# A change to a kernel

A Trainium2 kernel in Tile. Each change is traced through the code before it is run; then its result is given, and at the end why.

## The inputs

From the reference program:

~~~python
D_MODEL = 1024
BATCH = 1
SEQ = 2048
DEPTH = 1
N_MIXERS = 4
MIXER_WIDTH = D_MODEL // 4
D_MIX = N_MIXERS * MIXER_WIDTH
SGU_HEADS = 4
SGU_CHUNK = 128
S5_GROUP = 16
S5_GROUPS = MIXER_WIDTH // S5_GROUP
S5_STATE = 64
S5_DT_MIN = 1e-3
S5_DT_MAX = 1e-1
LRU_HEADS = 4
LRU_CONV = 4
LRU_C = 8.0
FOX_HEADS = 4
FOX_HEAD_DIM = MIXER_WIDTH // FOX_HEADS
ATTN_BLOCK = 128
D_FF = 4 * D_MODEL
RMS_EPS = 1e-6
D_IN_PROJ = 8 * MIXER_WIDTH + FOX_HEADS
kernel_name = "hybrid_parallel_heads_sgu_s5_rglru_fox"
_first_inputs = setup_inputs
_narrow_inputs = setup_inputs
~~~

The reference program's inputs, by name, type and shape:

~~~text
x: float32 [1, 2048, 1024]
norm1_g: float32 [1, 1024]
w_in: float32 [1, 1024, 2052]
sgu_norm_g: float32 [1, 256]
sgu_w: float32 [1, 4, 128, 128]
sgu_b: float32 [1, 4, 128]
s5_lambda_re: float32 [1, 16, 64]
s5_lambda_im: float32 [1, 16, 64]
s5_log_dt: float32 [1, 16]
s5_b_re: float32 [1, 16, 64, 16]
s5_b_im: float32 [1, 16, 64, 16]
s5_c_re: float32 [1, 16, 16, 64]
s5_c_im: float32 [1, 16, 16, 64]
s5_d: float32 [1, 256]
s5_glu_w: float32 [1, 256, 256]
s5_glu_b: float32 [1, 256]
lru_conv_w: float32 [1, 4, 256]
lru_conv_b: float32 [1, 256]
lru_wa: float32 [1, 4, 64, 64]
lru_ba: float32 [1, 4, 64]
lru_wx: float32 [1, 4, 64, 64]
lru_bx: float32 [1, 4, 64]
lru_lambda: float32 [1, 256]
fox_fgate_b: float32 [1, 4]
mix_norm_g: float32 [1, 1024]
w_out: float32 [1, 1024, 1024]
norm2_g: float32 [1, 1024]
w_mlp_in: float32 [1, 1024, 4096]
w_mlp_out: float32 [1, 4096, 1024]
final_g: float32 [1024]
~~~

## The kernel

This version passes the check below. Parts that the changes do not touch are left out, as marked.

~~~python
from contextlib import ExitStack
import concourse.bass as bass
import concourse.tile as tile
from concourse import mybir
F32 = mybir.dt.float32
F32R = mybir.dt.float32r
BF16 = mybir.dt.bfloat16
I32 = mybir.dt.int32
AF = mybir.ActivationFunctionType
ALU = mybir.AluOpType
AX = mybir.AxisListType
PSUM = bass.MemoryType.PSUM
DRAM = bass.MemoryType.DRAM
# ... lines 14 to 24 stand in the diff
    v.tensor_scalar(out=t.bitcast(I32), in0=m.bitcast(I32), scalar1=1, scalar2=None, op0=ALU.logical_shift_right)
    v.tensor_scalar(out=y.bitcast(I32), in0=t.bitcast(I32), scalar1=-1, scalar2=0x5F3759DF, op0=MUL, op1=ADD)
    for i in range(3):
        e.tensor_tensor(out=t, in0=y, in1=y, op=MUL)
        o = out if i == 2 else y
        if e is v:
            v.scalar_tensor_tensor(out=t, in0=t, scalar=-0.5, in1=m, op0=MUL, op1=MUL)
            v.scalar_tensor_tensor(out=o, in0=t, scalar=1.5, in1=y, op0=ADD, op1=MUL)
        else:
            e.tensor_tensor(out=t, in0=t, in1=m, op=MUL)
            e.tensor_scalar(out=t, in0=t, scalar1=-0.5, scalar2=1.5, op0=MUL, op1=ADD)
            e.tensor_tensor(out=o, in0=t, in1=y, op=MUL)
def behind(tc, eng):
    ins = next(i for i in reversed(tc.nc.cur_bb.bb.instructions) if i.engine == eng)
    return tc.issue_after(ins)
def transpose(nc, out, in_, ident):
    nc.tensor.transpose(out=out, in_=in_, identity=ident)
def split(nc, hi, lo, src, eng=None):
    nc.scalar.copy(out=hi, in_=src)
    if eng is not None:
        eng.tensor_tensor(out=lo, in0=src, in1=hi.bitcast(F32), op=SUB)
        return
    nc.vector.tensor_tensor(out=lo, in0=src, in1=hi.bitcast(F32), op=SUB)
def transpose_split(nc, ps, ident, h_tiles, g_col, hiT, loT, ncol=8):
    for k in range(ncol):
        pt = ps.tile([128, 512], F32, tag="tp", name="tp")
        for j, h in enumerate(h_tiles):
            transpose(nc, out=pt[:, j * 128:(j + 1) * 128], in_=h[:, k * 128:(k + 1) * 128], ident=ident)
        nc.scalar.activation(out=hiT[:, k, :], in_=pt, func=AF.Copy, scale=g_col[:, k:k + 1])
        nc.vector.scalar_tensor_tensor(out=loT[:, k, :], in0=pt, scalar=g_col[:, k:k + 1],
                                       in1=hiT[:, k, :].bitcast(F32), op0=MUL, op1=SUB)
        yield
class Small:
    def __init__(self, nc, pool, shape, nm):
        self.nc, self.pool, self.shape, self.nm, self.n = nc, pool, list(shape), nm, 0
    def t(self, dt=F32):
        self.n += 1
        nm = f"{self.nm}{self.n}"
        return self.pool.tile(self.shape, dt, tag=nm, name=nm)
    def tt(self, a, b, op, out=None):
        out = self.t() if out is None else out
        self.nc.vector.tensor_tensor(out=out, in0=a, in1=b, op=op)
        return out
    def ts(self, a, s1, op0, s2=None, op1=None, out=None):
        out = self.t() if out is None else out
        if op1 is None:
            self.nc.vector.tensor_scalar(out=out, in0=a, scalar1=s1, scalar2=None, op0=op0)
        else:
            self.nc.vector.tensor_scalar(out=out, in0=a, scalar1=s1, scalar2=s2, op0=op0, op1=op1)
        return out
    def stt(self, a, s, b, op0, op1, out=None):
        out = self.t() if out is None else out
        self.nc.vector.scalar_tensor_tensor(out=out, in0=a, scalar=s, in1=b, op0=op0, op1=op1)
        return out
    def exp(self, x):
        MAGIC = 12582912.0
        xc = self.ts(x, -87.0, MAX, 88.0, ALU.min)
        n = self.ts(xc, 1.4426950408889634, MUL, MAGIC, ADD)
        self.ts(n, -MAGIC, ADD, out=n)
        r = self.stt(n, -0.693359375, xc, MUL, ADD)
        self.stt(n, 2.12194440e-4, r, MUL, ADD, out=r)
        p = self.ts(r, 1.0 / 5040, MUL)
        for c in (1.0 / 720, 1.0 / 120, 1.0 / 24, 1.0 / 6, 0.5):
            self.stt(p, c, r, ADD, MUL, out=p)
        self.stt(p, 1.0, r, ADD, MUL, out=p)
        e2 = self.t(I32)
        self.nc.vector.tensor_scalar(out=e2, in0=n, scalar1=127.0, scalar2=8388608.0, op0=ADD, op1=MUL)
        self.stt(p, 1.0, e2.bitcast(F32), ADD, MUL, out=p)
        return self.stt(x, -87.0, p, ALU.is_ge, MUL, out=p)
    def softplus_neg(self, x):
        nx = self.ts(x, -1.0, MUL)
        e = self.exp(self.tt(x, nx, ALU.min))
        d = self.ts(e, 2.0, ADD)
        self.nc.vector.reciprocal(out=d, in_=d)
        s = self.tt(e, d, MUL)
        s2 = self.tt(s, s, MUL)
# ... lines 101 to 103 left out
        self.stt(p, 1.0, s, ADD, MUL, out=p)
        self.ts(p, 2.0, MUL, out=p)
        return self.stt(nx, 0.0, p, MAX, ADD, out=p)
    def cos_sin(self, th):
# ... lines 108 to 116 left out
        self.tt(c0, w, ADD, out=c0)
# ... lines 118 to 123 left out
    def cmul(self, a, b):
# ... lines 125 to 127 left out
        self.tt(ar, br, MUL, out=re)
        self.tt(ai, bi, MUL, out=t)
        self.tt(re, t, SUB, out=re)
        self.tt(ar, bi, MUL, out=im)
        self.tt(ai, br, MUL, out=t)
        self.tt(im, t, ADD, out=im)
        return re, im
    def unit(self, a):
        q = self.tt(a[0], a[0], MUL)
        t = self.tt(a[1], a[1], MUL)
        self.tt(q, t, ADD, out=q)
        self.ts(q, -0.5, MUL, 1.5, ADD, out=q)
        return self.tt(a[0], q, MUL), self.tt(a[1], q, MUL)
def row_bcast(nc, pool, src, n, nm):
    t = pool.tile([128, n], F32, tag=nm, name=nm)
    nc.sync.dma_start(out=t, in_=src.partition_broadcast(128))
    return t
def col(nc, pool, src, n, nm):
    t = pool.tile([128, n], F32, tag=nm, name=nm)
    nc.sync.dma_start(out=t, in_=src.rearrange("(k p) -> p k", p=128), allow_slow_non_contiguous=True)
    return t
class Clock:
    def __init__(self):
        self.t, self.last, self.later, self.fill, self.rate, self.due = 0.0, 0.0, [], iter(()), 0.0, 0.0
    def after(self, dt, fn, *a):
        self.later.append((self.t + dt, fn, a))
    def set_fill(self, gen, rate):
        self.fill, self.rate, self.due = gen, rate, 0.0
    def add(self, dt):
        self.t += dt
        if self.t - self.last >= 1.2:
            self.tick()
    def tick(self):
        dt, self.last = self.t - self.last, self.t
        while True:
            ready = [e for e in self.later if e[0] <= self.t]
# ... lines 164 to 166 left out
            self.later.remove(e)
# ... lines 168 to 172 left out
    def flush(self):
        while self.later:
            n = len(self.later)
            self.t += 1.3
            self.tick()
    def run_fill(self, until):
        for _ in self.fill:
            self.t += 1.28
            self.last = self.t
# ... lines 182 to 190 left out
    def tile(self, shape, dt, tag, name):
        return self.pool.tile(shape, dt, tag=self.tag, name=name)
# ... lines 193 to 201 left out
def z_phase(tc, cst, A, S, T, ck, right, s5ps, setup, rows, stage, forget):
    nc = tc.nc
    D = 1024
# ... lines 205 to 208 left out
    with ExitStack() as es:
        mine = ExitStack()
        P = lambda n, b, **k: es.enter_context(tc.tile_pool(name=n, bufs=b, reuse_waits="tile", **k))
        R = lambda n, b, **k: mine.enter_context(tc.tile_pool(name=n, bufs=b, reuse_waits="tile", side="right", **k))
# ... lines 213 to 215 left out
        sm = P("z_sm", 2)
# ... lines 217 to 222 left out
        xp = early.enter_context(tc.tile_pool(name="z_x", bufs=4, reuse_waits="tile", side="right"))
# ... lines 224 to 228 left out
        def consts_c():
# ... lines 230 to 244 left out
            for b in range(2):
                for e in range(2):
                    for gi, nm in enumerate(("lru_wa", "lru_wx")):
                        nc.sync.dma_start(out=wg[e * 64:(e + 1) * 64, gi, b, e * 64:(e + 1) * 64], in_=A[nm][0, 2 * b + e])
# ... lines 249 to 270 left out
        def quiet(fn, engines):
            with ExitStack() as e:
                for eng in engines:
                    e.enter_context(behind(tc, eng))
                return fn()
        def load(nm, shared=False, after=None):
            return quiet(lambda: load_(nm, shared), AFTER if after is None else after)
        def load_(nm, shared):
            n = sum(c for _, c in COLS[nm])
            kper = 512 // n if n <= 256 else 1
            res = []
            for i, k0 in enumerate(range(0, 8, kper)):
# ... lines 283 to 293 left out
                for c0, c in COLS[nm]:
# ... lines 295 to 297 left out
                for j in range(kper):
                    g = g1[:, k0 + j:k0 + j + 1]
                    nc.scalar.activation(out=wh[:, j, :], in_=raw[:, j, :], func=AF.Copy, scale=g)
# ... lines 301 to 309 left out
        def prep(qi, groups=(4,)):
# ... lines 311 to 313 left out
            ss = sm.tile([128, 4], F32, tag="ss", name="ss")
            rs = sm.tile([128, 4], F32, tag="rs", name="rs")
            for n, batch in enumerate(groups):
                j0 = sum(groups[:n])
                xs = {}
                for j in range(j0, j0 + batch):
                    xt = xp.tile([128, D], F32, tag="x", name="x")
                    nc.sync.dma_start(out=xt, in_=A["x"][0, qi * 512 + j * 128:qi * 512 + (j + 1) * 128, :])
                    jk = mp.tile([128, D], BF16, tag="jk", name="jk")
                    nc.scalar.activation(out=jk, in_=xt, func=AF.Square, accum_out=ss[:, j:j + 1])
                    xs[j] = xt
                    yield
                rsqrt_(nc, sm, rs[:, j0:j0 + batch], ss[:, j0:j0 + batch], 1.0 / D, "n1")
                for j in range(j0, j0 + batch):
                    nc.vector.tensor_scalar(out=xs[j], in0=xs[j], scalar1=rs[:, j:j + 1], scalar2=None, op0=MUL)
# ... lines 329 to 365 left out
        def conv(qi, b, pz):
# ... lines 367 to 372 left out
            tail = sm.tile([128, 3], F32, tag=f"ct{b}", name=f"ct{b}")
# ... lines 374 to 382 left out
        def mix_c1(qi, b, xc):
            gs = []
            for gi, bias in ((0, K["ba"]), (1, K["bx"])):
# ... lines 386 to 388 left out
                nc.scalar.activation(out=g, in_=pg, func=AF.Tanh, scale=0.5, bias=bias[:, b:b + 1])
                gs.append(g)
            r, i = gs
            nc.scalar.activation(out=r, in_=r, func=AF.Tanh, scale=K["s2"][:, b:b + 1], bias=K["s2"][:, b:b + 1])
# ... lines 393 to 398 left out
            nc.scalar.activation(out=sq, in_=r, func=AF.Sqrt, scale=-1.0)
# ... lines 400 to 406 left out
            ht = sm.tile([128, 1], F32, tag=f"ht{b}", name=f"ht{b}")
# ... lines 408 to 410 left out
        def scale_rows(qi, c0, y, nm):
            ss = sm.tile([128, 4], F32, tag=nm + "ss", name=nm + "ss")
            rs = sm.tile([128, 4], F32, tag=nm + "rs", name=nm + "rs")
            for j in range(4):
                jk = mpa.tile([128, 256], BF16, tag="jka", name="jka")
                nc.scalar.activation(out=jk, in_=y[:, j, :], func=AF.Square, accum_out=ss[:, j:j + 1])
            rsqrt_(nc, sm, rs, ss, 1.0 / 256, nm, nc.gpsimd)
            for j in range(4):
                nc.gpsimd.tensor_scalar(out=y[:, j, :], in0=y[:, j, :], scalar1=rs[:, j:j + 1], scalar2=1.0,
# ... lines 420 to 437 left out
        def use(qi, nm, ws):
            hT = hTs[qi]
            tsl = slice(qi * 512, (qi + 1) * 512)
            if nm == "cx":
# ... lines 442 to 447 left out
            elif nm in ("q", "k"):
                qk = 0 if nm == "q" else 1
                sc = 0.125 if nm == "q" else 1.0
                for b in range(2):
# ... lines 452 to 454 left out
                    nc.scalar.activation(out=hi, in_=pz, func=AF.Copy, scale=sc)
# ... lines 456 to 458 left out
            elif nm == "gb":
                gg = st.tile([128, 2, 512], F32, tag="gg", name="gg").rearrange("p j (k f) -> p (j k) f", f=256)
                state["gg", qi] = gg
                for j in range(4):
# ... lines 463 to 466 left out
                    r0 = qi * 512 + j * 128
                    nc.scalar.dma_start(out=S["zb"][r0:r0 + 128, :], in_=zb)
            elif nm == "uv":
                uvs = mpa.tile([128, 4, 512], F32, tag="uvs", name="uvs")
                ss = sm.tile([128, 4], F32, tag="ass", name="ass")
                rs = sm.tile([128, 4], F32, tag="ars", name="ars")
                for j in range(4):
                    pz = mm_tok(hT, j, ws)
                    nc.scalar.activation(out=uvs[:, j, :], in_=pz, func=AF.Gelu_apprx_tanh)
                    jk = mpa.tile([128, 256], BF16, tag="jka", name="jka")
                    nc.scalar.activation(out=jk, in_=uvs[:, j, 256:], func=AF.Square, accum_out=ss[:, j:j + 1])
                rsqrt_(nc, sm, rs, ss, 1.0 / 256, "na")
                for j in range(4):
                    nc.vector.scalar_tensor_tensor(out=uvs[:, j, 256:], in0=uvs[:, j, 256:], scalar=rs[:, j:j + 1],
# ... lines 481 to 483 left out
            else:
                for j in range(4):
# ... lines 486 to 494 left out
                    r0 = qi * 512 + j * 128
                    nc.gpsimd.dma_start(out=S["v"][r0:r0 + 128], in_=vt.bitcast(F32))
        def open_stage():
            mine.close()
            rp.clear()
            pools = [right.enter_context(tc.tile_pool(name=n, bufs=b, reuse_waits="tile", side="right"))
# ... lines 501 to 532 left out
        for qi in range(4):
# ... lines 534 to 537 left out
            if qi == 3:
                early.close()
                state["zs"] = rows(right.enter_context(tc.tile_pool(name="b_z", bufs=1, reuse_waits="tile")))
# ... lines 541 to 560 left out
J = 8
# ... lines 562 to 565 left out
def s5_setup(tc, cst, A, D5, r8_all, pool, ps):
# ... lines 567 to 570 left out
    T = lambda shape, nm, dt=F32: pool.tile(shape, dt, tag=nm, name=nm)
# ... lines 572 to 580 left out
    for half in range(NPR // NP):
        p0 = half * NP
# ... lines 583 to 606 left out
        mag = m.exp(m.tt(pre, dt, MUL))
        e1 = m.cos_sin(m.tt(pim, dt, MUL))
        a1 = m.tt(mag, e1[0], MUL), m.tt(mag, e1[1], MUL)
        nr = m.ts(a1[0], -1.0, ADD)
        den = m.tt(pre, pre, MUL)
        den = m.tt(den, m.tt(pim, pim, MUL), ADD)
        v.reciprocal(out=den, in_=den)
        fr = m.tt(m.tt(m.tt(nr, pre, MUL), m.tt(a1[1], pim, MUL), ADD), den, MUL)
        fi = m.tt(m.tt(m.tt(a1[1], pre, MUL), m.tt(nr, pim, MUL), SUB), den, MUL)
        a2 = m.cmul(a1, a1)
        a4 = m.cmul(a2, a2)
        r2 = m.tt(mag, mag, MUL)
        r4 = m.tt(r2, r2, MUL)
        m.tt(r4, r4, MUL, out=r8_all[:, prs])
# ... lines 621 to 721 left out
def s5_stage(tc, cst, A, D5, r8_all, zs, ys, pools, ps, T=2048):
# ... lines 723 to 726 left out
    NC = T // J
    CB = NC // 128
# ... lines 729 to 749 left out
    def part_u(zgs):
        us = []
        for two in range(2):
            pu = ps.tile([128, NC], F32, tag="m", name="pu")
# ... lines 754 to 756 left out
            u = wk.tile([128, NC], F32, tag=f"u{two}", name=f"u{two}")
# ... lines 758 to 760 left out
    def part_a(pr, Gt, Wt, Ct, Tt, us):
        cos, sin = Tt[:, 0, :NC], Tt[:, 1, :NC]
        pS = ps.tile([128, 2, NC], F32, tag="m", name="pS")
# ... lines 764 to 767 left out
        t = [w1.tile([128, NC], F32, tag=f"r{i}", name=f"r{i}") for i in range(4)]
# ... lines 769 to 774 left out
        r8 = r8_all[:, pr:pr + 1].to_broadcast([128, NC])
        q = [w1.tile([128, NC], F32, tag=f"q{i}", name=f"q{i}") for i in range(2)]
        for i in range(2):
            v.tensor_tensor_scan(out=q[i], data0=r8, data1=t[2 * i], initial=0.0, op0=MUL, op1=ADD)
        Sr = w1.tile([128, NC + 1], F32, tag="Sr", name="Sr", bufs=2)
        Si = w1.tile([128, NC + 1], F32, tag="Si", name="Si", bufs=2)
# ... lines 781 to 827 left out
    ss = big.tile([128, CB * J], F32, tag="bss", name="bss")
    rs = big.tile([128, CB * J], F32, tag="brs", name="brs")
# ... lines 830 to 843 left out
    for n in range(CB * J // JG):
# ... lines 845 to 853 left out
        nc.scalar.activation(out=gt, in_=gt, func=AF.Tanh, scale=0.5)
# ... lines 855 to 857 left out
        for j in range(JG):
            nc.scalar.activation(out=y[:, j, :], in_=gt[:, j, :], func=AF.Square, accum_out=ss[:, n * JG + j:n * JG + j + 1])
        rsqrt_(nc, big, rs[:, csl], ss[:, csl], 1.0 / 256, "nb")
        for j in range(JG):
            gp.tensor_scalar(out=gt[:, j, :], in0=gt[:, j, :], scalar1=rs[:, n * JG + j:n * JG + j + 1], scalar2=1.0,
# ... lines 863 to 868 left out
class Att:
    def __init__(self, tc, cst, S, es, ck, T=2048, H=4):
        self.tc, self.nc, self.cst, self.S, self.ck, self.T, self.H = tc, tc.nc, cst, S, ck, T, H
        self.PB, self.stored, self.left = PB, set(), len(ORDER)
        self.idle = False
        P = lambda n, b, **k: es.enter_context(tc.tile_pool(name=n, bufs=b, reuse_waits="tile", **k))
# ... lines 875 to 879 left out
        self.sm = P("a_sm", 12)
# ... lines 881 to 884 left out
    def load(self, G, h, eng=None):
        nc, S = self.nc, self.S
        eng = eng or nc.sync
        qt, ks, ngc = [], [], []
        for s in range(2):
            q = self.hd.tile([128, 512], F32R, tag=f"q{s}", name=f"q{s}", bufs=2)
            src = S["qk"][0, h, s, :, G * 512:(G + 1) * 512].rearrange("(o p) t -> o p t", o=1)
            eng.dma_start(out=q.bitcast(F32), in_=src.to_broadcast([2, 64, 512]))
            qt.append(q)
        for c in range(0, G + 1, 2):
# ... lines 895 to 897 left out
            eng.dma_start(out=k[:, :w].bitcast(F32), in_=S["qk"][1, h, :, :, sl].rearrange("s p t -> (s p) t"))
            n = self.hd.tile([128, 1024], F32, tag="ngc", name="ngc")
            eng.dma_start(out=n[:, :w], in_=S["negc"][h, sl].partition_broadcast(128))
# ... lines 901 to 913 left out
    def scores(self, units, us):
# ... lines 915 to 917 left out
        for n, (G, h) in enumerate(units):
            qt, ks, ngc = nxt
            u = us[n]
            ls = self.sm.tile([128, 4, 4], F32, tag="ls", name="ls", bufs=8)
            u["ls"], u["P"] = ls, {}
            for j in range(4):
                mx = self.sm.tile([128, 6], F32, tag="mx", name="mx")
                nm = 0
# ... lines 926 to 928 left out
                for c in range(G + 1):
# ... lines 930 to 938 left out
                    for a, b, t in parts:
                        nc.vector.tensor_tensor_reduce(out=p[:, a:b], in0=s_[:, a:b], in1=cq if t is None else t[:, a:b],
                                                       scale=1.0, scalar=-3.0e38, op0=ADD, op1=MAX,
                                                       accum_out=mx[:, nm:nm + 1])
                        nm += 1
                    if c == G:
                        ng = self.sm.tile([128, 1], F32, tag="ng", name="ng")
                        nc.vector.tensor_reduce(out=ng, in_=mx[:, :nm], axis=AX.X, op=MAX, negate=True)
                        for c2 in range(G + 1):
                            w2 = 512 if c2 < G else (j + 1) * 128
                            pc = u["P"][j, c2]
                            nc.scalar.activation(out=pc[:, :w2], in_=pc[:, :w2], func=AF.Exp, bias=ng,
                                                 accum_out=ls[:, j, c2:c2 + 1])
# ... lines 952 to 955 left out
                    self.made += 1
# ... lines 957 to 971 left out
    def value(self, n, u, G, h, kk, parts, yo):
# ... lines 973 to 982 left out
        if kk == nk - 1:
            ob = self.op.tile([128, 512], F32, tag="ob", name="ob", bufs=2)
            nc.scalar.copy(out=ob, in_=o)
            rl = self.sm.tile([128, 4, 1], F32, tag="rl", name="rl", bufs=3)
            lt = self.sm.tile([128, 4, 1], F32, tag="lt", name="lt", bufs=3)
# ... lines 988 to 998 left out
    def store(self, G, yo):
        nc, sm = self.nc, self.sm
        ss = sm.tile([128, 4], F32, tag="ss", name="ss", bufs=2)
        rs = sm.tile([128, 4], F32, tag="rs", name="rs", bufs=2)
        for j in range(4):
            jk = self.op.tile([128, self.H * 64], BF16, tag="jk", name="jk")
            nc.scalar.activation(out=jk, in_=yo[:, j], func=AF.Square, accum_out=ss[:, j:j + 1])
        rsqrt_(nc, sm, rs, ss, 1.0 / 256, "nd")
        for j in range(4):
            nc.gpsimd.tensor_scalar(out=yo[:, j], in0=yo[:, j], scalar1=rs[:, j:j + 1], scalar2=1.0, op0=MUL, op1=MUL)
# ... lines 1009 to 1014 left out
    def run(self, rates):
        self.rates = rates
        H, LAG = self.H, 2
        units = [(G, h) for G in ORDER for h in range(H)]
        us = [dict() for _ in units]
        self.made = gone = 0
# ... lines 1021 to 1024 left out
        for n, (G, h) in enumerate(units):
# ... lines 1026 to 1035 left out
            for kk in range(4 * G + 4):
# ... lines 1037 to 1039 left out
                for _ in range(2):
                    if self.made - gone < self.PB - 2 and next(sc, self) is self:
# ... lines 1042 to 1079 left out
def wout_weights(tc, cst, A, ks, wp, raws, ws):
    nc = tc.nc
    def parts(k, raw):
        g = cst["gm"][:, k:k + 1]
        wh, wl = ws[k]
        nc.scalar.activation(out=wh, in_=raw, func=AF.Copy, scale=g)
# ... lines 1086 to 1103 left out
def wout_jobs(tc, cst, ws, S, x, tiles, pools, ps_t, ps_o, ready, late):
    nc = tc.nc
    yp, tp, xp = pools
    ys, got, jobs, todo, half = {}, {}, [], list(tiles), []
    def row(a, t):
        return a[t * 128:(t + 1) * 128, :]
    def choose():
        for t in half:
            if ready(t):
                half.remove(t)
                jobs.append((t, range(6, 8), None))
                return True
        if todo:
# ... lines 1117 to 1119 left out
            else:
                half.append(t)
# ... lines 1122 to 1124 left out
    def fetch(n):
        tt, ks, _ = jobs[n]
        y = yp.tile([128, 1024], F32, tag="y", name="y")
        nc.sync.dma_start(out=y[:, :len(ks) * 128], in_=S["ys"][tt * 128:(tt + 1) * 128, ks[0] * 128:(ks[-1] + 1) * 128])
# ... lines 1129 to 1139 left out
    def start(n):
        while n >= len(jobs):
# ... lines 1142 to 1144 left out
                    yield
            elif half:
                yield
            else:
                return
        for i in range(0, len(jobs[n][1]), 4):
            if (n, i) not in got:
                turn(n, i)
                yield
    yield from start(0)
    n = 0
    while n < len(jobs):
        tt, ks, src = jobs[n]
        xp.append(xp.pop(0))
        xt = xp[-1].tile([128, 1024], F32, tag="x", name="x")
        if src is not None:
            nc.sync.dma_start(out=xt, in_=src)
        m = n + 1
        if late and n >= N0:
            yield from late.pop(0)
        if choose():
            fetch(m)
        for f in range(2):
            nsl = slice(f * 512, (f + 1) * 512)
            po = ps_o()
            for i, k in enumerate(ks):
                if f == 1 and i % 4 == 0 and m in ys and (m, i) not in got and i < len(jobs[m][1]):
                    turn(m, i)
                hi, lo = got[n, i]
                wh, wl = ws[k]
                nc.tensor.matmul(po, lhsT=hi, rhs=wh[:, nsl], start=(i == 0), stop=False)
                nc.tensor.matmul(po, lhsT=hi, rhs=wl[:, nsl], start=False, stop=False)
                nc.tensor.matmul(po, lhsT=lo, rhs=wh[:, nsl], start=False, stop=(i == len(ks) - 1))
                if i == len(ks) - 1 and src is None:
                    nc.scalar.copy(out=xt[:, nsl], in_=po)
                elif i == len(ks) - 1:
                    nc.vector.tensor_tensor(out=xt[:, nsl], in0=po, in1=xt[:, nsl], op=ADD)
                if i % 2:
                    yield
        if src is None:
            nc.gpsimd.dma_start(out=S["x1"][tt], in_=xt, accum_op=ADD)
        else:
            nc.gpsimd.dma_start(out=S["x1"][tt], in_=xt)
        n = m
        yield from start(n)
FIRST = {
    1: (((0, 0), (1, 1), -1), ((0, 0), (1, 1), 1), (((0, 0), 1), ((1, 1), -1))),
    2: (((1, 0), (1, 1), 1), ((0, 0), None, 1), (((1, 0), 1), ((1, 1), -1))),
    3: (((0, 0), None, 1), ((0, 1), (1, 1), -1), (((0, 1), 1), ((1, 1), -1))),
    4: (((1, 1), None, 1), ((1, 0), (0, 0), -1), (((0, 0), -1), ((1, 0), 1))),
    5: (((0, 0), (0, 1), 1), ((1, 1), None, 1), (((0, 0), -1), ((0, 1), 1))),
    6: (((1, 0), (0, 0), 1), ((0, 0), (0, 1), 1), (((1, 1), 1),)),
    7: (((0, 1), (1, 1), 1), ((1, 0), (1, 1), 1), (((0, 0), 1),)),
}
SECOND = {
    1: (((0, 0), (1, 1), -1), ((0, 0), (1, 1), -1), (((0, 0), 1), ((1, 1), 1))),
    2: (((1, 0), (1, 1), -1), ((0, 0), None, 1), (((1, 0), 1), ((1, 1), -1))),
    3: (((0, 0), None, 1), ((0, 1), (1, 1), 1), (((0, 1), 1), ((1, 1), 1))),
    4: (((1, 1), None, 1), ((1, 0), (0, 0), 1), (((0, 0), 1), ((1, 0), 1))),
    5: (((0, 0), (0, 1), -1), ((1, 1), None, 1), (((0, 0), 1), ((0, 1), -1))),
    6: (((1, 0), (0, 0), -1), ((0, 0), (0, 1), 1), (((1, 1), 1),)),
    7: (((0, 1), (1, 1), -1), ((1, 0), (1, 1), 1), (((0, 0), 1),)),
# ... lines 1207 to 1212 stand in the diff
    jobs = []
    for i in OUT_ORDER:
        if (i, c) in S2:
            a, b = (w2[(c * 2 + x[0]) * 1024:(c * 2 + x[0] + 1) * 1024, x[1] * 512:(x[1] + 1) * 512] for x in SECOND[i][1][:2])
            for r in range(4):
                rs = slice(r * 256, (r + 1) * 256)
                jobs.append((S2[i, c][rs], a[rs], b[rs]))
    LAG = 3
    for n in range(len(jobs) + LAG):
        if n < len(jobs):
            to, a, _ = jobs[n]
            with behind(tc, SP):
                nc.sync.dma_start(out=to, in_=a)
        if n >= LAG:
            to, _, b = jobs[n - LAG]
            with behind(tc, POOL):
                nc.gpsimd.dma_start(out=to, in_=b, accum_op=ADD)
        yield
class MLP:
    def __init__(self, tc, cst, final_g, x1, hT, w1, w2, S2, out, T=2048):
        self.tc, self.nc, self.cst, self.x1, self.hT, self.w1, self.w2, self.out, self.T = tc, tc.nc, cst, x1, hT, w1, w2, out, T
        self.final_g, self.S2 = final_g, S2
        self.D, self.FF = w1.shape
        self.KD = self.D // 128
        self.HT = 1024
        self.NC = 2
        self.NP = self.FF // 128 // self.NC // 2
        self.es = ExitStack()
        self.P = lambda n, b, **k: self.es.enter_context(tc.tile_pool(name=n, bufs=b, reuse_waits="tile", **k))
        P = self.P
        self.bp = P("m_b", 2)
        self.raw = P("m_raw", 6)
        self.rw = P("m_rw", 5)
        self.wp = P("m_w", 4)
        self.htp = P("m_ht", 2)
        self.sm = P("m_sm", 2)
        self.jkp = P("m_jk", 1)
        self.ps_i = P("m_psi", 3, space=PSUM)
        self.halves = list(reversed(range(T // self.HT)))
    def prep(self, half):
# ... lines 1253 to 1260 stand in the diff
                nc.sync.dma_start(out=xt, in_=self.x1[half * self.HT // 128 + m * 2 + j])
                jk = self.jkp.tile([128, D], BF16, tag="jk", name="jk")
# ... lines 1263 to 1269 stand in the diff
                yield
            for k in range(0, self.KD, 2):
                pt = self.ps_i.tile([128, 2, 256], F32, tag="pi", name="tp")
                for kk in range(2):
                    for j, h in enumerate(xs):
                        transpose(nc, out=pt[:, kk, j * 128:(j + 1) * 128], in_=h[:, (k + kk) * 128:(k + kk + 1) * 128],
                                  ident=self.cst["ident"])
                ht = self.htp.tile([128, 2, 256], F32, tag="ht", name="ht")
                nc.vector.tensor_tensor(out=ht, in0=pt, in1=g2[:, k:k + 2].to_broadcast([128, 2, 256]), op=MUL)
                ts = slice(m % 2 * 256, (m % 2 + 1) * 256)
                nc.sync.dma_start(out=self.hT[half * 2 + m // 2][k // 2][:, :, ts].rearrange("k p t -> p k t"), in_=ht)
                yield
    def united(self, raw, sign):
        if sign:
            self.nc.gpsimd.tensor_tensor(out=raw[:, 0], in0=raw[:, 0], in1=raw[:, 1], op=ADD if sign > 0 else SUB)
        return raw[:, 0]
    def load(self, blocks):
        raw = self.raw.tile([128, 2, 512], F32, tag="raw", name="raw")
        for n, b in enumerate(blocks):
            self.nc.sync.dma_start(out=flat(raw[:, n], b), in_=b)
        return raw
    def tokens_side(self, half, i):
        a, b, sign = FIRST[i][1]
        bh = self.bp.tile([128, 4, 512], F32R, tag="bh", name="bh")
        bl = self.bp.tile([128, 4, 512], F32R, tag="bl", name="bl")
        yield bh, bl
        for k in range(4):
            raw = self.load([self.hT[half * 2 + x[1]][2 * x[0] + k // 2][k % 2] for x in (a, b) if x])
            split(self.nc, bh[:, k], bl[:, k], self.united(raw, sign if b else 0))
            yield
    def weight(self, block):
        raw = self.rw.tile([128, 512], F32, tag="raw", name="raw")
        self.nc.sync.dma_start(out=flat(raw, block), in_=block)
        return self.parts(raw)
    def weight_pair(self, blocks, sign):
        return self.parts(self.united(self.load(blocks), sign))
    def parts(self, raw):
        wh = self.wp.tile([128, 512], F32R, tag="wh", name="wh")
        wl = self.wp.tile([128, 512], F32R, tag="wl", name="wl")
        split(self.nc, wh, wl, raw)
        return wh, wl
    def tile_row(self, c, p, second):
        return (c * 2 * self.NP + second * self.NP + p) * 128
    def first_weight(self, c, i, p):
        a, b, sign = FIRST[i][0]
        rows = lambda w, f: w[:, f:f + 128].rearrange("(k p) f -> p k f", p=128)
        w = [rows(self.w1[x[1] * 512:(x[1] + 1) * 512], self.tile_row(c, p, x[0])) for x in (a, b) if x]
        return self.weight_pair(w, sign) if b else self.weight(w[0])
    def second_weight(self, half, c, i, p):
        a, b, sign = SECOND[i][1]
        if (i, c) in self.S2 and (half, c) != (self.halves[0], 0):
            return self.weight(self.S2[i, c][p * 128:(p + 1) * 128])
        w = [self.w2[f:f + 128, x[1] * 512:(x[1] + 1) * 512] for x in (a, b) if x for f in (self.tile_row(c, p, x[0]),)]
        return self.weight_pair(w, sign) if b else self.weight(w[0])
    def hidden_side(self, i, p):
        a, b, sign = SECOND[i][0]
        src = self.C[a[1], a[0], p]
        if b:
            s = self.sp.tile([128, 512], F32, tag="s", name="s")
            self.nc.gpsimd.tensor_tensor(out=s, in0=src, in1=self.C[b[1], b[0], p], op=ADD if sign > 0 else SUB)
            src = s
        sh = self.shp.tile([128, 512], F32R, tag="sh", name="sh")
        sl = self.shp.tile([128, 512], F32R, tag="sl", name="sl")
        split(self.nc, sh, sl, src)
        return sh, sl
    def product_in(self, i, p, w, b, first, last):
        nc = self.nc
        (wh, wl), (bh, bl) = w, b
        pt = self.ps_i.tile([128, 512], F32, tag="pi", name="pi")
        for k in range(4):
            sl = slice(k * 128, (k + 1) * 128)
            nc.tensor.matmul(pt, lhsT=wh[:, sl], rhs=bh[:, k], start=(k == 0), stop=False)
            nc.tensor.matmul(pt, lhsT=wh[:, sl], rhs=bl[:, k], start=False, stop=False)
            nc.tensor.matmul(pt, lhsT=wl[:, sl], rhs=bh[:, k], start=False, stop=(k == 3))
        for blk, sign in FIRST[i][2]:
            if blk in first:
                self.C[blk[0], blk[1], p] = self.cp.tile([128, 512], F32, tag=f"c{blk[0]}{blk[1]}{p}", name="c")
                nc.scalar.activation(out=self.C[blk[0], blk[1], p], in_=pt, func=AF.Copy, scale=float(sign))
            else:
                self.gather(self.C[blk[0], blk[1], p], pt, sign)
            if blk in last:
                c = self.C[blk[0], blk[1], p]
                nc.scalar.activation(out=c, in_=c, func=AF.Relu)
                nc.scalar.activation(out=c, in_=c, func=AF.Square)
    def gather(self, to, pt, sign):
        if sign > 0:
            self.nc.vector.tensor_tensor(out=to, in0=pt, in1=to, op=ADD)
        else:
            self.nc.vector.scalar_tensor_tensor(out=to, in0=pt, scalar=-1.0, in1=to, op0=MUL, op1=ADD)
    def product_out(self, p, v, s, po):
        nc = self.nc
        (vh, vl), (sh, sl) = v, s
        for t in range(4):
            ts = slice(t * 128, (t + 1) * 128)
# ... lines 1364 to 1379 stand in the diff
        self.cp = P("m_c", 1)
        self.sp = P("m_s", 3)
        self.shp = P("m_sh", 4)
        accp = P("m_acc", 1)
        ps_o = P("m_pso", 5, space=PSUM)
        self.C, self.acc = {}, {}
        ends = {}
        for order, table, n in ((IN_ORDER, FIRST, 0), (OUT_ORDER, SECOND, 1)):
            seen, last = {}, {}
            for i in order:
                for blk, _ in table[i][2]:
                    seen.setdefault(blk, i)
                    last[blk] = i
# ... lines 1393 to 1399 stand in the diff
                half, _, _, i = groups[n]
                g = self.tokens_side(half, i)
                sides[groups[n]] = next(g)
                return g
            return iter(())
        def make(n):
            if n >= len(steps):
                return
            half, c, out, i, p = steps[n]
            if not out:
                made[n] = (self.first_weight(c, i, p),)
            else:
                made[n] = self.second_weight(half, c, i, p), self.hidden_side(i, p)
        for _ in side(0):
            pass
        for n in range(AHEAD):
            make(n)
        nxt, more, part = 1, iter(()), iter(())
        sums = None
        for n, (half, c, out, i, p) in enumerate(steps):
            if c == 0 and not out and i == IN_ORDER[3]:
                self.acc[p] = accp.tile([128, self.D], F32, tag=f"acc{p}", name="acc")
                with behind(self.tc, SP):
                    nc.sync.dma_start(out=self.acc[p], in_=self.x1[half * self.HT // 128 + p])
            if c == 1 and not out:
                if i == IN_ORDER[0] and p == 0:
                    k = self.halves.index(half) + 1
                    more = self.prep(self.halves[k]) if k < len(self.halves) else iter(())
                if n % 4:
                    next(more, None)
                if i == IN_ORDER[-1]:
                    for _ in more:
                        pass
            if half == self.halves[0] and out:
                if i == OUT_ORDER[0] and p == 0:
                    sums = weight_sums(self.tc, self.w2, self.S2, 1 - c)
                if n % 3 == 0:
                    next(sums, None)
                if i == OUT_ORDER[-1]:
                    for _ in sums:
                        pass
            make(n + AHEAD)
            if not out and p == 1:
                part = side(nxt)
                nxt += 1
            if not out and 1 <= p < 6:
                next(part, None)
            got = made.pop(n)
            first, last = (e[i] for e in ends[out])
# ... lines 1449 to 1455 stand in the diff
                own = 4 if OUT_ORDER.index(i) % 2 == 0 else 1
# ... lines 1457 to 1471 stand in the diff
def later(ends, i):
    return [ends[j] for j in OUT_ORDER[OUT_ORDER.index(i) + 1:]]
RATES = 2.3, 0.5
NX, NO, XB = 2, 3, 2
def hybrid_kernel(tc, A, out, T=2048):
    nc = tc.nc
    with ExitStack() as top:
        cp = top.enter_context(tc.tile_pool(name="const", bufs=1))
        dp = top.enter_context(tc.tile_pool(name="scratch", bufs=1, space=DRAM))
        ident = cp.tile([128, 128], F32, name="ident")
        nc.gpsimd.memset(ident, 1.0)
        nc.gpsimd.affine_select(out=ident, in_=ident, pattern=[[-1, 128]], compare_op=ALU.is_equal, fill=0.0, base=0,
                                channel_multiplier=1)
        cst = dict(ident=ident)
        S = dict(fl=cp.tile([128, T // 128, 4], F32, name="fl"),
                 zb=dp.tile([T, 256], F32, name="zb"), qk=dp.tile([2, 4, 2, 64, T], F32, name="qk"),
                 v=dp.tile([T, 4, 2, 64], F32, name="v"), ys=dp.tile([T, 1024], F32, name="ys"),
                 negc=dp.tile([4, T], F32, name="negc"), x1=[dp.tile([128, 1024], F32, name=f"x1_{t}") for t in range(T // 128)],
                 hT=[[dp.tile([2, 128, 512], F32, name=f"hT_{q}_{k}") for k in range(4)] for q in range(T // 512)])
        S2 = {(i, c): dp.tile([1024, 512], F32, name=f"s2_{i}{c}") for i in OUT_ORDER if SECOND[i][1][1] and i != 1 for c in range(2)}
        D5 = s5_scratch(dp)
        r8 = cp.tile([128, NPR], F32, name="r8")
        pool = lambda es, n, b, **k: es.enter_context(tc.tile_pool(name=n, bufs=b, reuse_waits="tile", **k))
        def consts(a1):
            ones = a1.tile([128, 128], F32, name="ones")
            nc.gpsimd.memset(ones, 1.0)
            upper = a1.tile([128, 128], F32, name="upper")
            nc.gpsimd.affine_select(out=upper, in_=ones, pattern=[[1, 128]], compare_op=ALU.is_ge, fill=0.0, base=0,
                                    channel_multiplier=-1)
            cst.update(ones=ones, upper=upper)
            ii = cp.tile([128, 64], F32, name="ii")
            nc.gpsimd.tensor_tensor(out=ii, in0=ident[:, 0:64], in1=ident[:, 64:128], op=ADD)
            cst["ii"] = ii
        ck = Clock()
        with tc.manual_schedule(engines={mybir.EngineType.PE}):
            side = ExitStack()
            p5 = Banks()
            def forget():
                es = ExitStack()
                a1 = pool(es, "f_one", 1, side="right")
                consts(a1)
                forget_gates(tc, cst, A, S, a1, p5, ck, es.close, T)
            eo, ew, ea = ExitStack(), ExitStack(), ExitStack()
            ps_t, ps_o, wo_x, st = [None], [None], [], {}
            x = A["x"][0]
            tiles = [4 * G + j for G in ORDER for j in range(4)]
            def bank():
                b = ps_o[0]
                if st["at"].idle and len(b) == 1:
                    b.append((st["at"].ps_s, "s"))
                b.append(b.pop(0))
                p, t = b[-1]
                return p.tile([128, 512], F32, tag=t, name="po")
            def beside(p, ps, zs, gg):
                for n, s in (("gm", "mix_norm_g"), ("g2", "norm2_g")):
                    cst[n] = col(nc, cp, A[s][0], 8, n)
                yield from s5_stage(tc, cst, A, D5, r8, zs, S["ys"], p, ps, T)
                side.close()
                ws = {}
                wo = [pool(eo, "o_y", 2, side="right")]
                w6 = pool(eo, "o_w", 1, side="right")
# ... lines 1533 to 1536 left out
                wp = pool(eo, "o_w2", 1, side="right")
                wo += [pool(eo, "o_t", 3, side="right"), [pool(eo, "o_x", XB, side="right")]]
                wo_x.append(wo[2])
                ps_o[0] = [(pool(ew, "o_pso", 1, space=PSUM, side="right"), "po")]
# ... lines 1541 to 1553 left out
            ps_t[0] = pool(eo, "o_pst", 2, space=PSUM, side="right")
            at.idle = False
            ps_o[0] = [(pool(eo, "o_pso2", NO, space=PSUM, side="right"), "po")]
            if NX:
                wo_x[0].append(pool(eo, "o_x3", NX, side="right"))
            p0 = M.prep(M.halves[0])
# ... lines 1560 to 1588 left out
~~~

## The check

Each version is built for the chip and then run in the instruction-level simulator with its race detector on. The run must end, and the outputs must be finite and agree with the reference within bounds. A version can fail by a data race, a semaphore race, a deadlock, NaN or inf, wrong values, a read of memory that it has not written, or a refusal by the build. The simulator fills memory that was never written with NaN and refuses most reads of bytes that still belong to an earlier tile. Tile gives a tile its slot at its first write; tiles of one tag take their slots in the order in which the code first writes them, while other ready work may be reordered; a deadlock over slots is found when the kernel is built. The race detector takes semaphore waits and drains, with what follows from them, as order. Queue order serves between TensorE's matmuls and transposes, except in the row-tile case below; on another engine it does not order a compute instruction's write after an earlier compute instruction's read, whatever the distance. It also counts as data races, when nothing orders them, two engines on one PSUM bank and 32-partition quadrant, reads included; two matmuls from different row tiles of one tiling mode into one bank and quadrant; and two Pool instructions in which different Q7 cores both read or both write the same 16 partitions, the cores being counted from each operand's start partition. A wait on an engine's compute instruction covers its earlier compute instructions. Most reads of SBUF or PSUM bytes last written under another tensor's name are refused, padding included.

## Change 1, to the kernel above

~~~diff
--- before.py
+++ after.py
@@ -14,11 +14,9 @@
 ADD, SUB, MUL, MAX = ALU.add, ALU.subtract, ALU.mult, ALU.max
 EPS = 1e-6
 SP, ACT, DVE, POOL = (getattr(mybir.EngineType, n) for n in ("SP", "Activation", "DVE", "Pool"))
-def rsqrt_(nc, pool, out, ss, inv_n, nm, eng=None):
+def rsqrt_(nc, pool, out, ss, inv_n, nm, eng=None, wide=None):
     shp = list(ss.shape)
-    m = pool.tile(shp, F32, tag=nm + "m", name=nm + "m")
-    y = pool.tile(shp, F32, tag=nm + "y", name=nm + "y")
-    t = pool.tile(shp, F32, tag=nm + "t", name=nm + "t")
+    m, y, t = (pool.tile([shp[0], wide or shp[1]], F32, tag=nm + k, name=nm + k)[:, :shp[1]] for k in "myt")
     v = nc.vector
     e = eng or v
     e.tensor_scalar(out=m, in0=ss, scalar1=inv_n, scalar2=EPS, op0=MUL, op1=ADD)
@@ -1207,6 +1205,7 @@
 }
 IN_ORDER = (1, 4, 5, 7, 3, 2, 6)
 OUT_ORDER = (3, 5, 6, 1, 2, 4, 7)
+RIGHT = (1, 3, 5, 6)
 AHEAD = 2
 def weight_sums(tc, w2, S2, c):
     nc = tc.nc
@@ -1253,8 +1252,8 @@
         nc, D = self.nc, self.D
         g2 = self.cst["g2"].rearrange("p (k o) -> p k o", o=1)
         for m in range(self.HT // 256):
-            ss = self.sm.tile([128, 2], F32, tag="ss", name="ss")
-            rs = self.sm.tile([128, 2], F32, tag="rs", name="rs")
+            ss = self.sm.tile([128, 4], F32, tag="ss", name="ss")[:, :2]
+            rs = self.sm.tile([128, 4], F32, tag="rs", name="rs")[:, :2]
             xs = []
             for j in range(2):
                 xt = self.raw.tile([128, D], F32, tag="raw", name="h")
@@ -1263,7 +1262,7 @@
                 nc.scalar.activation(out=jk, in_=xt, func=AF.Square, accum_out=ss[:, j:j + 1])
                 xs.append(xt)
             yield
-            rsqrt_(nc, self.sm, rs, ss, 1.0 / D, "n2")
+            rsqrt_(nc, self.sm, rs, ss, 1.0 / D, "n2", wide=4)
             for j in range(2):
                 nc.vector.tensor_scalar(out=xs[j], in0=xs[j], scalar1=rs[:, j:j + 1], scalar2=None, op0=MUL)
             for _ in range(3):
@@ -1364,16 +1363,28 @@
             nc.tensor.matmul(po[t], lhsT=sh[:, ts], rhs=vh, start=(p == 0), stop=False)
             nc.tensor.matmul(po[t], lhsT=sh[:, ts], rhs=vl, start=False, stop=False)
             nc.tensor.matmul(po[t], lhsT=sl[:, ts], rhs=vh, start=False, stop=(p == self.NP - 1))
-    def finish(self, half, tt, gf):
-        nc, sm, acc = self.nc, self.sm, self.acc[tt]
-        ss = sm.tile([128, 1], F32, tag="fss", name="fss")
-        rs = sm.tile([128, 1], F32, tag="frs", name="frs")
+    def finish_right(self, tt, gf):
+        acc, t = self.acc[tt][:, 512:], tt % 4
+        if t == 0:
+            self.ssr = self.sm.tile([128, 4], F32, tag="fsr", name="fsr")
         jk = self.jkp.tile([128, self.D], BF16, tag="jk", name="jk")
-        nc.scalar.activation(out=jk, in_=acc, func=AF.Square, accum_out=ss)
-        rsqrt_(nc, sm, rs, ss, 1.0 / self.D, "fn")
-        nc.vector.scalar_tensor_tensor(out=acc, in0=acc, scalar=rs, in1=gf, op0=MUL, op1=MUL)
-        r0 = half * self.HT + tt * 128
-        nc.gpsimd.dma_start(out=self.out[r0:r0 + 128, :], in_=acc)
+        self.nc.scalar.activation(out=jk[:, :512], in_=acc, func=AF.Square, accum_out=self.ssr[:, t:t + 1])
+        self.nc.gpsimd.tensor_tensor(out=acc, in0=acc, in1=gf[:, 512:], op=MUL)
+    def finish_left(self, half, rt, gf, ssr, queues):
+        nc, sm = self.nc, self.sm
+        ss = sm.tile([128, 4], F32, tag="ss", name="fss")
+        rs = sm.tile([128, 4], F32, tag="rs", name="frs")
+        for t in range(4):
+            jk = self.jkp.tile([128, self.D], BF16, tag="jk", name="jk")
+            nc.scalar.activation(out=jk[:, :512], in_=self.acc[4 * rt + t][:, :512], func=AF.Square, accum_out=ss[:, t:t + 1])
+        nc.vector.tensor_tensor(out=ss, in0=ss, in1=ssr, op=ADD)
+        rsqrt_(nc, sm, rs, ss, 1.0 / self.D, "n2", wide=4)
+        for t in range(4):
+            acc, r = self.acc[4 * rt + t], rs[:, t:t + 1]
+            nc.scalar.activation(out=acc[:, 512:], in_=acc[:, 512:], func=AF.Copy, scale=r)
+            nc.vector.scalar_tensor_tensor(out=acc[:, :512], in0=acc[:, :512], scalar=r, in1=gf[:, :512], op0=MUL, op1=MUL)
+            r0 = half * self.HT + (4 * rt + t) * 128
+            queues[t % len(queues)].dma_start(out=self.out[r0:r0 + 128, :], in_=acc)
     def run(self):
         nc, P, NP = self.nc, self.P, self.NP
         P("m_pad", 1).tile([128, 32], F32, tag="pad", name="pad")
@@ -1393,7 +1404,7 @@
             ends[n] = {i: [b for b in seen if seen[b] == i] for i in order}, {i: [b for b in last if last[b] == i] for i in order}
         steps = [(half, c, out, i, p) for half in self.halves for c in range(self.NC) for out in range(2)
                  for i in (OUT_ORDER if out else IN_ORDER) for p in range(NP)]
-        made, sides = {}, {}
+        made, sides, right = {}, {}, {}
         groups = [s[:4] for s in steps if s[4] == 0 and not s[2]]
         def side(n):
             if n < len(groups):
@@ -1449,7 +1460,7 @@
             if not out:
                 self.product_in(i, p, got[0], sides[half, c, out, i], first, last)
                 continue
-            if p == 0 and c == self.NC - 1 and i == OUT_ORDER[5]:
+            if p == 0 and c == self.NC - 1 and i == OUT_ORDER[3]:
                 gf = self.raw.tile([128, self.D], F32, tag="raw", name="gf")
                 nc.sync.dma_start(out=gf, in_=self.final_g.partition_broadcast(128))
             if p == 0:
@@ -1457,15 +1468,18 @@
                 po = [ps_o.tile([128, 512], F32, tag="po", name="po") for _ in range(own)] + \
                      [self.ps_i.tile([128, 512], F32, tag="pi", name="po") for _ in range(4 - own)]
             self.product_out(p, *got, po)
+            if c == self.NC - 1 and i in (OUT_ORDER[4], OUT_ORDER[5]) and p in RIGHT:
+                rt = 0 if i == OUT_ORDER[4] else 1
+                self.finish_right(4 * rt + RIGHT.index(p), gf)
+                right[rt] = self.ssr
             if p == NP - 1:
                 for t in range(4):
                     for (rt, d), sign in SECOND[i][2]:
                         self.gather(self.acc[4 * rt + t][:, d * 512:(d + 1) * 512], po[t], sign)
-                    if c == self.NC - 1:
-                        for rt in range(2):
-                            if (rt, 0) in last and all((rt, 1) not in e for e in later(ends[1][1], i)) or \
-                                    (rt, 1) in last and all((rt, 0) not in e for e in later(ends[1][1], i)):
-                                self.finish(half, 4 * rt + t, gf)
+                if c == self.NC - 1 and i in (OUT_ORDER[5], OUT_ORDER[6]):
+                    rt = 1 if i == OUT_ORDER[5] else 0
+                    end = half == self.halves[-1] and rt == 0
+                    self.finish_left(half, rt, gf, right[rt], (nc.sync, nc.scalar) if end else (nc.gpsimd,))
         self.es.close()
 def flat(to, block):
     return to.rearrange("p (k f) -> p k f", k=4) if len(block.shape) == 3 else to
~~~

### Trace

1. The diff, hunk by hunk.
 - `rsqrt_`: gains `wide`; m, y, t are `[128, wide or n]` tiles cut to `[:, :n]`, under the same tags.
 - `RIGHT = (1, 3, 5, 6)`: a new constant.
 - `prep`: `ss` and `rs` become `[128, 4]` cut to two columns, with `wide=4` for tags n2m, n2y, n2t.
 - `finish` is replaced by `finish_right` (tag `fsr`, `jk`, the right 512 columns of acc, a Pool multiply by `gf`) and `finish_left` (tags `ss`, `rs`, n2*, both halves of acc, and a list of output queues).
 - `run`: a dict `right`; `gf` loads at `OUT_ORDER[3]` instead of `[5]`; `finish_right` is called at groups 4 and 5, `finish_left` at groups 5 and 6.

2. `rsqrt_`. All printed callers pass two-dimensional `ss`: `[128, 4]`, `ss[:, j0:j0 + batch]`, `ss[:, csl]`. With `wide=None` the tile is `[128, n]` and the cut covers all of it. With `wide=4` in `prep`, n is 2. The bitcast to I32 now acts on a slice, with equal element size, as `k[:, :w].bitcast(F32)` does. Could columns 2 and 3 be read unwritten? Every operation uses the `[:, :2]` view: m is written by the first tensor_scalar, t by the shift, y by the third operation, each before its first read. No uncovered column is read.

3. When is each block of acc complete? From `SECOND[i][2]` in the order 3, 5, 6, 1, 2, 4, 7:
 - 3 touches (0,1),(1,1); 5 touches (0,0),(0,1); 6 touches (1,1); 1 touches (0,0),(1,1); 2 touches (1,0),(1,1); 4 touches (0,0),(1,0); 7 touches (0,0).
 - The last writers are therefore (0,1): 5, (1,1): 2, (1,0): 4, (0,0): 7.
 `OUT_ORDER[4]` is 2, so `finish_right` with rt=0 runs after the gathers of 5, and none of 6, 1, 2, 4, 7 touches (0,1). `OUT_ORDER[5]` is 4, so rt=1 runs from p=1 of group 4, after the gathers of 2 at p=7; groups 4 and 7 do not touch (1,1). `finish_left` for rt=1 follows the gathers of 4, and for rt=0 those of 7. Both match, and the calls sit under `c == self.NC - 1`, the last pass.

4. The loop over p. NP = 4096/128/2/2 = 8, so p takes 0 to 7. For rt=0: p=1 gives tt=0 and a new `ssr`; p=3 gives tt=1; p=5 tt=2; p=6 tt=3. For rt=1: tt = 4, 5, 6, 7, and `tt % 4` is 0, 1, 2, 3. All four columns of `ssr` are written before `finish_left`, which runs after p=7. `right[rt]` holds the right tile although `self.ssr` is replaced at rt=1.

5. Slots of `fsr`: bufs=2. In the first half right[0] and right[1] are both live from group 4 on: two tiles in two slots. The second half's first tile comes after both `finish_left` reads in the code. No third live tile arises.

6. The arithmetic. Square of acc's right half is taken before the Pool multiply by `gf[:, 512:]`, and Tile orders that write after the ACT read. `ss + ssr` is the sum over 1024 columns, times 1/1024, then the root. The right half becomes acc·gf·r, by the ACT Copy with scale r; the left is acc·r·gf. The earlier formula was acc·r·gf for the whole row, so the values agree up to rounding.

7. Engine legality. The Pool multiply has three SBUF operands starting at partition 0, so each core stays on its own 16 partitions. No PSUM operand is given to Pool. The ACT scale is a `[128, 1]` fp32 column, which the Trainium skill's ScalarE page allows as a per-partition operand. DVE inputs all start at partition 0. DMAs from sync and scalar are plain copies without cast, legal on HWDGE.

8. `gf` sits in `m_raw`, six slots under tag `raw`, now from p=0 of group i=1 to the end of group 7. What else takes raw meanwhile? In pass c=1, blocks 4 and 7 come from `S2` through `rw`, and 2 is a single block through `rw`. Only i=1 is a pair outside `S2`: p=0, 1, 2 are made by `make(n + AHEAD)` before `gf`, and p=3 to 7 after it, five loads. Then group 7 at p=6 and p=7 makes the next half's first two weights, FIRST[1] pairs: two more loads, seven after `gf`. Token sides load only in input groups, and `prep` is drained at IN_ORDER[-1].

9. Could the sixth load after `gf` stall for ever? Each raw tile is freed once `united` and `split` have read it, so five slots remain to circulate with allocation from a free pool. If that load did take `gf`'s slot, it would wait for the rt=0 `finish_left`. That depends on the gathers of group 7, whose weights and hidden sides were made earlier; none needs the waiting load, whose matmul follows group 7 on TensorE. Work ready on ACT, DVE and Pool may go ahead of the split. No cycle is visible.

10. Shared tags `ss`, `rs`, n2*. The next half's `prep` finishes in the input groups of c=1, before either `finish_left`. `finish_left` writes ss column by column through `accum_out`, all four, before the DVE add reads them; `ssr` is filled by the same kind of access. `rs` is written on four columns by the last DVE operation before any read. Tile names `fss` and `ss` share slots, but each read follows writes under its own name. `jk` has one slot and is never read, so only write order matters, all on ACT.

11. acc after the change. The output DMA reads the whole row after the ACT write (right) and the DVE write (left); both are tracked. The next half's load into `acc{p}` is the first write of a new tile in a one-slot tag, and waits for that DMA. With `end`, the four rows alternate between sync and scalar, writing disjoint 128-row blocks of `out`. The Trainium skill's DMA page says queues give no completion order, but no two of these DMAs touch the same bytes.

12. `behind(tc, POOL)` in `weight_sums` may now hang its accumulating DMA behind a `finish_right` multiply. That multiply needs earlier gathers, `gf` and the ACT read of the same half; the edge runs in code order and adds no cycle. Pool space: five tags (fss, frs, fnm, fny, fnt) go and one (`fsr`) comes, so `m_sm` shrinks. PSUM pools and bank turns are untouched.

13. Weighing: completion order, indices, slots and legality all close. The riskiest new access is the longer hold of `gf` in `raw` while seven further loads pass; it closes because five loads circulate and `finish_left` depends on none of the later ones. The forecast is a run that ends with values inside the bounds.

Verdict before the run: it passes the check (chance of passing: 87 in 100).

### Result

The version passed the check. It also gave the right result on a Trainium2 chip.

## Why change 1 passed

A near version was refused by the build:

~~~text
ValueError: Not enough space for pool "m_acc" with 32 kb per partition, max_allocated=0 in MemoryType.SB. There was 31.9375 kb per partition left
  Pool allocated at kernel.py:1242
  line 1602, in kernel: hybrid_kernel(tc, aps, out[0])
  line 1494, in hybrid_kernel: with ExitStack() as top:
~~~

From that version to this one:

~~~diff
--- before.py
+++ after.py
@@ -15,9 +15,7 @@
 EPS = 1e-6
 SP, ACT, DVE, POOL = (getattr(mybir.EngineType, n) for n in ("SP", "Activation", "DVE", "Pool"))
-def rsqrt_(nc, pool, out, ss, inv_n, nm, eng=None):
+def rsqrt_(nc, pool, out, ss, inv_n, nm, eng=None, wide=None):
     shp = list(ss.shape)
-    m = pool.tile(shp, F32, tag=nm + "m", name=nm + "m")
-    y = pool.tile(shp, F32, tag=nm + "y", name=nm + "y")
-    t = pool.tile(shp, F32, tag=nm + "t", name=nm + "t")
+    m, y, t = (pool.tile([shp[0], wide or shp[1]], F32, tag=nm + k, name=nm + k)[:, :shp[1]] for k in "myt")
     v = nc.vector
     e = eng or v
@@ -1255,6 +1253,6 @@
         g2 = self.cst["g2"].rearrange("p (k o) -> p k o", o=1)
         for m in range(self.HT // 256):
-            ss = self.sm.tile([128, 2], F32, tag="ss", name="ss")
-            rs = self.sm.tile([128, 2], F32, tag="rs", name="rs")
+            ss = self.sm.tile([128, 4], F32, tag="ss", name="ss")[:, :2]
+            rs = self.sm.tile([128, 4], F32, tag="rs", name="rs")[:, :2]
             xs = []
             for j in range(2):
@@ -1265,5 +1263,5 @@
                 xs.append(xt)
             yield
-            rsqrt_(nc, self.sm, rs, ss, 1.0 / D, "n2")
+            rsqrt_(nc, self.sm, rs, ss, 1.0 / D, "n2", wide=4)
             for j in range(2):
                 nc.vector.tensor_scalar(out=xs[j], in0=xs[j], scalar1=rs[:, j:j + 1], scalar2=None, op0=MUL)
@@ -1375,11 +1373,11 @@
     def finish_left(self, half, rt, gf, ssr, queues):
         nc, sm = self.nc, self.sm
-        ss = sm.tile([128, 4], F32, tag="fss", name="fss")
-        rs = sm.tile([128, 4], F32, tag="frs", name="frs")
+        ss = sm.tile([128, 4], F32, tag="ss", name="fss")
+        rs = sm.tile([128, 4], F32, tag="rs", name="frs")
         for t in range(4):
             jk = self.jkp.tile([128, self.D], BF16, tag="jk", name="jk")
             nc.scalar.activation(out=jk[:, :512], in_=self.acc[4 * rt + t][:, :512], func=AF.Square, accum_out=ss[:, t:t + 1])
         nc.vector.tensor_tensor(out=ss, in0=ss, in1=ssr, op=ADD)
-        rsqrt_(nc, sm, rs, ss, 1.0 / self.D, "fn")
+        rsqrt_(nc, sm, rs, ss, 1.0 / self.D, "n2", wide=4)
         for t in range(4):
             acc, r = self.acc[4 * rt + t], rs[:, t:t + 1]
~~~

The place that could most easily have broken is SBUF space. The near version was refused at `m_acc`: 32 kb were needed per partition and 31.9375 were left, so 0.0625 kb, 64 bytes, were missing.

`m_sm` is `P("m_sm", 2)`. Its tiles are 4 to 16 bytes per partition, and Tile pads an SBUF slot to 32, so each tag costs 64 bytes. The kernel before had ten tags there: `ss`, `rs`, three n2, `fss`, `frs`, three fn, 640 bytes. The near version kept all ten and added `fsr`: eleven tags, 704 bytes, 64 more, exactly the shortfall. That the kernel before fitted with nothing to spare is inferred, not printed.

In this version `finish_left` takes `tag="ss"`, `tag="rs"` and `"n2"`, so only six tags remain, 384 bytes. Sharing is sound: `prep` and `finish_left` both allocate `[128, 4]` under them, `wide=4` gives the n2 tiles that shape too, and `[:, :2]` keeps `prep` off the unwritten columns. `finish_left` writes four columns before `ss` is read.

The deciding rule is one set of `bufs` slots per tag, each padded; it comes from Tile, and the message confirms the amount.

The trace in hindsight. The space line in step 12 decided it: "five tags (fss, frs, fnm, fny, fnt) go and one (`fsr`) comes", so `m_sm` shrinks. The recount agrees, ten tags to six, 640 to 384 bytes. It formed no byte total, and did not see that the pool left no room for one more tag.

Step 13 is false where it says "five loads circulate": five slots remain beside `gf`, and seven loads pass through them, as steps 8 and 9 say.

Step 9 rested partly on reordering by the scheduler; the build and run settle that no slot deadlock arises from holding `gf`. The run also settles the order doubts on `acc`, `ssr` and the shared tags. No step named a second fault.

To carry over. When a change adds small statistics tiles to a nearly full SBUF, count tags times `bufs` times the padded 32 bytes rather than the tile bytes. When tags are then shared between users, check that each reads only columns it wrote under its own tile.
